# A change to a kernel

A Trainium2 kernel in Tile. Each change is traced through the code before it is run; then its result is given, and at the end why.

## The inputs

From the reference program:

~~~python
D_MODEL = 1024
BATCH = 1
SEQ = 2048
DEPTH = 1
D_MIX = 2 * D_MODEL
D_ATT = D_MIX // 2
ATT_HEAD_DIM = 64
ATT_HEADS = D_ATT // ATT_HEAD_DIM
ATT_STEPS = 128
DILATIONS = (1, 4, 16)
D_SSM = D_MIX - D_ATT
SSM_HEAD_DIM = 64
SSM_HEADS = D_SSM // SSM_HEAD_DIM
SSM_GROUPS = 2
SSM_STATE = 128
CONV_WIDTH = 4
CHUNK = 128
D_CONV = D_SSM + 2 * SSM_GROUPS * SSM_STATE
D_IN_PROJ = 4 * D_ATT + D_SSM + D_CONV + SSM_HEADS
SPLITS = (D_ATT, 2 * D_ATT, 3 * D_ATT, 4 * D_ATT, 4 * D_ATT + D_SSM, 4 * D_ATT + D_SSM + D_CONV)
NORM_EPS = 1e-5
kernel_name = 'hybrid_dilated_attn_ssd_block'
_drawn_inputs = setup_inputs
def setup_inputs(seed: int = 0) -> dict:
    key = jax.random.key(seed)
    ks = jax.random.split(key, 14)
    beta = (8.0 * DEPTH) ** -0.25
    f32 = jnp.float32
    x = jax.random.normal(ks[0], (BATCH, SEQ, D_MODEL), f32)
    col_scale = np.ones((D_IN_PROJ,), np.float32)
    col_scale[2 * D_ATT:3 * D_ATT] = beta
    col_scale[4 * D_ATT + D_SSM:4 * D_ATT + 2 * D_SSM] = beta
    w_in = jax.random.normal(ks[1], (DEPTH, D_MODEL, D_IN_PROJ), f32) * (D_MODEL ** -0.5) * jnp.asarray(col_scale)
    conv_w = jax.random.normal(ks[2], (DEPTH, CONV_WIDTH, D_CONV), f32) * (CONV_WIDTH ** -0.5)
    conv_b = 0.02 * jax.random.normal(ks[3], (DEPTH, D_CONV), f32)
    dt0 = jnp.exp(jax.random.uniform(ks[4], (DEPTH, SSM_HEADS), f32, math.log(1e-3), math.log(1e-1)))
    dt_bias = dt0 + jnp.log(-jnp.expm1(-dt0))
    a_log = jnp.log(jax.random.uniform(ks[5], (DEPTH, SSM_HEADS), f32, 1.0, 16.0))
    d_skip = 1.0 + 0.1 * jax.random.normal(ks[6], (DEPTH, SSM_HEADS), f32)
    att_norm_g = 1.0 + 0.1 * jax.random.normal(ks[7], (DEPTH, D_ATT), f32)
    ssm_norm_g = 1.0 + 0.1 * jax.random.normal(ks[8], (DEPTH, D_SSM), f32)
    w_out = jax.random.normal(ks[9], (DEPTH, D_MIX, D_MODEL), f32) * (D_MIX ** -0.5) * beta
    ln_g = 1.0 + 0.1 * jax.random.normal(ks[10], (DEPTH, D_MODEL), f32)
    ln_b = 0.02 * jax.random.normal(ks[11], (DEPTH, D_MODEL), f32)
    return {'x': x, 'w_in': w_in, 'conv_w': conv_w, 'conv_b': conv_b, 'dt_bias': dt_bias,
            'a_log': a_log, 'd_skip': d_skip, 'att_norm_g': att_norm_g, 'ssm_norm_g': ssm_norm_g,
            'w_out': w_out, 'ln_g': ln_g, 'ln_b': ln_b}
def setup_inputs(seed=0):
    import zlib
    import numpy as np
    out = dict(_drawn_inputs(seed))
    spreads = {}
    factors = {'conv_b': 3.806, 'ln_b': 2.849, 'd_skip': 2.683}
    for name, (base, spread) in spreads.items():
        noise = np.random.default_rng([zlib.crc32(name.encode()), seed]).standard_normal(out[name].shape)
        drawn = base * np.exp(spread * noise) if base else spread * noise
        out[name] = __import__('jax').numpy.asarray(drawn.astype(out[name].dtype))
    for name, factor in factors.items():
        out[name] = (out[name] * factor).astype(out[name].dtype)
    return out
~~~

## The kernel

This version passes the check below. Parts that the changes do not touch are left out, as marked.

~~~python
from contextlib import ExitStack
import numpy as np
import concourse.bass as bass
import concourse.tile as tile
from concourse import mybir
from concourse._compat import with_exitstack
F32 = mybir.dt.float32
F32R = mybir.dt.float32r
AF = mybir.ActivationFunctionType
OP = mybir.AluOpType
PSUM = bass.MemoryType.PSUM
DRAM = bass.MemoryType.DRAM
S = 2048
D = 1024
NR = 16
NJ = 128
BIG = 1.0e30
EPS = 1e-5
RR = [4 * (r % 4) + r // 4 for r in range(NR)]
OPTS = dict(schedule_with_timeline_sim=True)
ALPHA = float(np.float32(2.0 ** 0.25))
@with_exitstack
def hybrid_layer(ctx, tc, xT, xc, w52, wv, convw, convb, dtb, alog, dskp, gcol, wout,
                 lng, lnb, tabs, cst, out):
    nc = tc.nc
    def dap(t, off, ap):
        return bass.AP(tensor=t.tensor, offset=t.offset + off, ap=ap)
    ORDER = [*range(8, 16), *range(8)]
    consts = ctx.enter_context(tc.tile_pool(name="consts", bufs=1))
    dram = ctx.enter_context(tc.tile_pool(name="scr", bufs=1, space=DRAM))
    def dtile(name, shape):
        return dram.tile(shape, F32, name=name, tag=name)
# ... lines 33 to 53 left out
    ident = consts.tile([128, 128], F32, name="ident")
    one = consts.tile([128, 1], F32, name="one")
    nc.gpsimd.memset(one, 1.0)
    epst = consts.tile([128, 1], F32, name="epst")
    nc.gpsimd.memset(epst, EPS)
    gc = consts.tile([128, 16], F32, name="gc")
    def evac(i, o, a):
        if i % 2:
            nc.vector.tensor_copy(o, a)
        else:
            nc.scalar.copy(o, a)
    LEFT = ("B11", "T1", "B21", "T2", "B22", "T4", "T3")
    with ExitStack() as c1:
        sm = c1.enter_context(tc.tile_pool(name="sm", bufs=1))
        pp = c1.enter_context(tc.tile_pool(name="pp", bufs=5, space=PSUM))
        ss = c1.enter_context(tc.tile_pool(name="ss", bufs=3, space=PSUM))
        tri = sm.tile([128, 128], F32, name="tri")
        cw = sm.tile([128, 12, 4], F32, name="cw")
        cb = sm.tile([128, 12], F32, name="cb")
        dsk = sm.tile([128, 8], F32, name="dsk")
        def sums_load(pool, p, k):
            r = [pool.tile([128, 1024], F32, name="st", bufs=4 if p == 0 else 2) for _ in range(2)]
            for h in range(2):
                kk = k + 4 * h
                nc.sync.dma_start(r[h], xT[kk * 128:(kk + 1) * 128, p * 1024:(p + 1) * 1024])
            return r
        def sums_part(pool, p, k, r, c):
            b11, b12, b21, b22 = r[0][:, 0:512], r[0][:, 512:1024], r[1][:, 0:512], r[1][:, 512:1024]
            nm, o, a, b = (("T1", b11, b12, b11), ("T3", b12, b22, b12), ("T2", b22, b22, b11),
                           ("T4", b21, b22, b21))[c]
            nc.vector.tensor_tensor(o, a, b, op=OP.subtract)
            t = pool.tile([128, 2, 512], F32R, name="to", bufs=6 if p == 0 else 2)
            nc.scalar.copy(t[:, 0], o)
            nc.vector.tensor_tensor(t[:, 1], o, t[:, 0].bitcast(F32), op=OP.subtract)
            nc.sync.dma_start(dap(d_T[p, nm], k * 512, [[2048, 128], [128 * 2048, 2], [1, 512]]), t.bitcast(F32))
        def split_w(e, hf, raw, t, store=True):
            g = gc[:, e:e + 1]
            nc.scalar.activation(t[:, 0], raw, AF.Copy, scale=g)
            nc.vector.scalar_tensor_tensor(t[:, 1], raw, g, t[:, 0].bitcast(F32), op0=OP.mult, op1=OP.subtract)
            put_w = lambda queue: queue.dma_start(d_wo[e][:, :, hf * 512:hf * 512 + 512], t.bitcast(F32))
            if store:
                put_w(nc.sync)
            else:
                after(2, lambda: put_w(nc.gpsimd))
        with tc.tile_pool(name="ts", bufs=1, reuse_waits="tile") as ts, \
                tc.tile_pool(name="xp", bufs=1, reuse_waits="tile") as xp, \
                tc.tile_pool(name="vp", bufs=1, side="right", reuse_waits="tile") as vp:
            xh, xl = [[None, None] for k in range(8)], [[None, None] for k in range(8)]
            for i in range(2):
                for k in range(8):
                    xh[k][i] = xp.tile([128, 1024], F32R, name=f"xh{k}_{i}")
                    xl[k][i] = xp.tile([128, 1024], F32R, name=f"xl{k}_{i}")
            vw = {}
            COLS = ((0, 256), (256, 256), (512, 256), (768, 272))
            def load_v(pc, k):
                c0, w = COLS[pc]
                vh, vl = [vp.tile([128, 272], F32R, name=f"v{p}{k}")[:, 0:w] for p in "hl"]
                raw = vp.tile([128, 272], F32, name="vraw", bufs=5)[:, 0:w]
                nc.sync.dma_start(raw, wv[:, k, c0:c0 + w])
                nc.scalar.copy(vh, raw)
                nc.gpsimd.tensor_tensor(vl, raw, vh.bitcast(F32), op=OP.subtract)
                vw[k] = (vh, vl)
            def v_mm(ps, pc, r, k):
                s = slice(r % 8 * NJ, r % 8 * NJ + NJ)
                h, l = xh[k][r // 8][:, s], xl[k][r // 8][:, s]
                ps = ps[:, 0:COLS[pc][1]]
                nc.tensor.matmul(ps, h, vw[k][0], start=(k == 0), stop=False)
                nc.tensor.matmul(ps, h, vw[k][1], start=False, stop=False)
                nc.tensor.matmul(ps, l, vw[k][0], start=False, stop=(k == 7))
            vts = {}
            dtj = vp.tile([128, 256], F32, name="dtj")
            def v_out(ps, pc, r):
                c0, w = COLS[pc][0], 256
                if pc == 3:
                    nc.vector.tensor_copy(dtj[:, 16 * r:16 * r + 16], ps[:, w:w + 16])
                r4, s4 = r // 4, r % 4
                if s4 == 0:
                    vts[0] = vp.tile([128, 4, 256], F32, name="vt", bufs=2)
                vt = vts[0]
                evac(r, vt[:, s4, :], ps[:, 0:w])
                if s4 == 3:
                    nc.sync.dma_start(dap(d_v[0], r4 * 4 * 128 * D + c0, [[D, 128], [128 * D, 4], [1, w]]), vt)
            def load_x(k, i):
                st = ts.tile([128, 1024], F32, name="st", bufs=4)
                for s in [slice(0, 512), slice(512, 1024)] if k == i == 0 else [slice(0, 1024)]:
                    nc.sync.dma_start(st[:, s], xT[k * 128:(k + 1) * 128, i * 1024:(i + 1) * 1024][:, s])
                    nc.scalar.copy(xh[k][i][:, s], st[:, s])
                    nc.vector.tensor_tensor(xl[k][i][:, s], st[:, s], xh[k][i].bitcast(F32)[:, s],
                                            op=OP.subtract)
            def quarters(p):
                for k in range(4):
                    for nm, kk, s in (("B11", k, 0), ("B21", k + 4, 0), ("B22", k + 4, 512)):
                        for a, x in enumerate((xh, xl)):
                            nc.sync.dma_start(d_T[p, nm][a][:, k], x[kk][p].bitcast(F32)[:, s:s + 512])
            for pc in range(4):
                for i in range(2):
                    pst = [pp.tile([128, 512], F32, name="pp") for _ in range(5)]
                    pst += [ss.tile([128, 512], F32, name="ss") for _ in range(3)]
# ... lines 152 to 174 left out
                if pc > 1:
                    for e in range(4 * pc - 8, 4 * pc - 4):
                        raw = ts.tile([128, 1024], F32, name="st", bufs=4)
                        nc.sync.dma_start(raw, wout[e * 128:(e + 1) * 128])
                        for hf in range(2):
                            split_w(e, hf, raw[:, 512 * hf:512 * hf + 512],
                                    ts.tile([128, 2, 512], F32R, name="to", bufs=6))
            nc.sync.dma_start(d_dt.rearrange("j r h -> j (r h)"), dtj)
        wp = c1.enter_context(tc.tile_pool(name="wp", bufs=7, reuse_waits="tile"))
        wr = c1.enter_context(tc.tile_pool(name="wr", bufs=7, reuse_waits="tile"))
        tp = c1.enter_context(tc.tile_pool(name="tp", bufs=1, reuse_waits="tile"))
        ev = c1.enter_context(tc.tile_pool(name="ev", bufs=6, reuse_waits="tile"))
        def token_side(p):
            T = []
            def step(nm):
                def f():
                    T.append([tp.tile([128, 4, 512], F32R, name=f"T{nm}{x}") for x in "hl"])
                    for a, t in enumerate(T[-1]):
                        nc.gpsimd.dma_start(t.rearrange("p k t -> p (k t)"),
                                            d_T[p, nm][a].rearrange("p k t -> p (k t)"))
                return f
            return T, [step(nm) for nm in LEFT]
        def column_load(ct0, ct1, queue=nc.gpsimd, part=False):
            q = {}
            def load(nm, ct, h):
                q[nm] = wr.tile([128, 4, 128], F32, name="wr")
                queue.dma_start(q[nm], w52[ct][:, 4 * h:4 * h + 4, :])
            def first():
                q["S1"] = wr.tile([128, 4, 128], F32, name="wr")
                load("A11", ct0, 0)
            if part:
                return q, [lambda: load("A11", ct0, 0), lambda: load("A12", ct0, 1), lambda: load("A22", ct1, 1)]
            return q, [first, lambda: load("A12", ct0, 1), lambda: load("A22", ct1, 1), lambda: load("A21", ct1, 0)]
        SUMS = (1, 3, 4, 6)
        def column_side(q, save=None):
            W = []
            tt = lambda o, a, b, op=OP.subtract: nc.vector.tensor_tensor(q[o], q[a], q[b], op=op)
            def slot():
                W.append(wp.tile([128, 2, 4, 128], F32R, name="w"))
            def two(i, nm):
                t = W[i]
                nc.scalar.copy(t[:, 0], q[nm])
                nc.gpsimd.tensor_tensor(t[:, 1], q[nm], t[:, 0].bitcast(F32), op=OP.subtract)
                if save is not None and i in SUMS:
                    nc.sync.dma_start(d_wc[save, i], t.bitcast(F32).rearrange("p a k c -> p (a k c)"))
            def sums():
                tt("S1", "A21", "A22", OP.add)
                tt("A21", "A11", "A21")
# ... lines 223 to 227 left out
        def column_reload(u, q):
            W = []
            def step(i):
                t = wp.tile([128, 2, 4, 128], F32R, name="w")
                if i in SUMS:
                    nc.gpsimd.dma_start(t.rearrange("p a k c -> p (a k c)"), d_wc[u, i])
                else:
                    nm = {0: "A11", 2: "A12", 5: "A22"}[i]
                    nc.scalar.copy(t[:, 0], q[nm])
                    nc.gpsimd.tensor_tensor(t[:, 1], q[nm], t[:, 0].bitcast(F32), op=OP.subtract)
                W.append(t)
            return W, [lambda: None] + [lambda i=i: step(i) for i in range(7)]
        later, count = {}, [0]
        def after(n, f):
            later.setdefault(count[0] + n, []).append(f)
        def flush():
            while later.get(count[0]):
                later[count[0]].pop(0)()
            count[0] += 1
        def products(W, T, fin, to=None):
            def mm(ps, i, start=True):
                w, (th, tl) = W[i], T[i]
                for k in range(4):
                    nc.tensor.matmul(ps, w[:, 0, k], th[:, k], start=start and k == 0, stop=False,
                                     skip_group_check=not start)
                    nc.tensor.matmul(ps, w[:, 0, k], tl[:, k], start=False, stop=False,
                                     skip_group_check=not start)
                    nc.tensor.matmul(ps, w[:, 1, k], th[:, k], start=False, stop=(k == 3),
                                     skip_group_check=not start)
            def keep(ps):
                e = ev.tile([128, 512], F32, name="ev")
                nc.scalar.copy(e, ps)
                return e
            def put(ci, q, a, e, op=OP.add):
                if to:
                    v = lambda x: x.rearrange("p (s j) -> p s j", j=NJ)
                    nc.vector.tensor_tensor(to(ci, q), v(a), v(e), op=op)
                else:
                    nc.vector.tensor_tensor(e, a, e, op=op)
                after(1, lambda: fin(ci, q, e))
            pa, pd, pc, pb = [pp.tile([128, 512], F32, name="pp") for _ in range(4)]
# ... lines 269 to 290 left out
        def fin_z(p, i):
            def f(ci, q, e):
                nc.scalar.activation(e, e, AF.Silu)
                s = 512 * (2 * p + q)
                nc.sync.dma_start(d_za[i + ci][:, s:s + 512], e)
            return f
        def fin_qk(p, i, scale):
            dh, dl = (d_kh, d_kl) if scale == 1.0 else (d_qh, d_ql)
            def f(ci, q, e):
                hi = ev.tile([128, 512], F32R, name="ev")
                nc.scalar.activation(hi, e, AF.Copy, scale=scale)
                nc.vector.scalar_tensor_tensor(e, e, scale, hi.bitcast(F32), op0=OP.mult, op1=OP.subtract)
                s = slice(512 * (2 * p + q), 512 * (2 * p + q) + 512)
                nc.sync.dma_start(dh[i + ci][:, s], hi.bitcast(F32))
                nc.sync.dma_start(dl[i + ci][:, s], e)
            return f
        def fin_zs(p, i):
            t = cp.tile([128, 16, 2, 8, 8], F32, name="ez", bufs=1)
            def f(ci, q, e):
                nc.scalar.activation(t[:, :, ci, 4 * q:4 * q + 4].rearrange("p n r j -> p r n j"),
                                     e.rearrange("p (r n j) -> p r n j", r=4, j=8), AF.Silu)
                if (ci, q) == (1, 0):
                    nc.sync.dma_start(dap(d_zs[i // 4], 256 * p + i % 4 * 64,
                                          [[512, 128], [128 * 512, 16], [1, 128]]),
                                      t.rearrange("p n c r j -> p n (c r j)"))
            return f
        def fin_u(i):
            def f(ci, q, e):
                nc.sync.dma_start(d_cu[i + ci][:, q], e)
            return f
        def conv_tile(i, U):
            u = cp.tile([128, 19, NJ], F32, name="U", bufs=2)
            for tb in range(2):
                nc.gpsimd.dma_start(u[:, 3 + tb:19:4, :], d_cu[i][:, tb].rearrange("p (s j) -> p s j", j=NJ))
            nc.gpsimd.dma_start(u[:, 0, 1:NJ], d_cu[i][:, 1, 3 * NJ:4 * NJ - 1])
            nc.gpsimd.memset(u[:, 0:3, 0:1], 0.0)
            U.append(u)
        def conv_fin(i, U):
            def f(ci, q, e):
                nc.vector.tensor_copy(U[ci][:, 1 + q, 1:NJ], U[ci][:, 17 + q, 0:NJ - 1])
                if (ci, q) in ((1, 0), (0, 1)):
                    for n, g in enumerate(conv_steps(U[ci], i + ci)):
                        after((0, 1, 2, 3, 5)[n] + 4 * ci, g)
            return f
        def conv_steps(U, i):
            acc = []
            def first():
                acc.append(cp.tile([128, NR, NJ], F32, name="acc", bufs=1))
                nc.scalar.activation(acc[0], U[:, 0:16, :], AF.Copy, scale=cw[:, i, 0:1])
            def tap(j):
                return lambda: nc.vector.scalar_tensor_tensor(acc[0], U[:, j:j + 16, :], cw[:, i, j:j + 1], acc[0],
                                                              op0=OP.mult, op1=OP.add)
# ... lines 343 to 356 left out
        dts = sm.tile([128, 16, 16], F32, name="dts")
        cs = sm.tile([128, 16, 16], F32, name="cs")
        een = sm.tile([128, 16, 16], F32, name="een")
        dec = sm.tile([128, 16, 16], F32, name="dec")
        def decays(dp):
            ones = dp.tile([128, 128], F32, name="ones")
            nc.gpsimd.memset(ones, 1.0)
            dtbt = dp.tile([128, 16], F32, name="dtbt")
            nc.sync.dma_start(dtbt, dtb)
            al = dp.tile([128, 16], F32, name="al")
            nc.sync.dma_start(al, alog)
            bb = lambda a: a[:, None, :].to_broadcast([128, 16, 16])
            v3 = lambda a: a.rearrange("p (n h) -> p n h", h=16)
            xr = dp.tile([128, 16, 16], F32, name="xr")
            for r in range(NR):
                nc.sync.dma_start(xr[8 * r:8 * r + 8], dap(d_dt, r * 16, [[256, 8], [2048, 16], [1, 16]]))
            yield
            nc.vector.tensor_tensor(xr, xr, bb(dtbt), op=OP.add)
            u = dp.tile([128, 16, 16], F32, name="u")
            nc.scalar.activation(u, xr, AF.Abs)
            nc.scalar.activation(u, u, AF.Exp, scale=-1.0)
            z = dp.tile([128, 16, 16], F32, name="z")
            nc.vector.tensor_scalar(z, u, 2.0, None, op0=OP.add)
            nc.vector.reciprocal(z, z)
            nc.vector.tensor_tensor(z, z, u, op=OP.mult)
            z2 = dp.tile([128, 16, 16], F32, name="z2")
            nc.vector.tensor_tensor(z2, z, z, op=OP.mult)
            h = dp.tile([128, 16, 16], F32, name="h")
            nc.vector.tensor_scalar(h, z2, 2.0 / 17, 2.0 / 15, op0=OP.mult, op1=OP.add)
            for m in (13, 11, 9, 7, 5, 3, 1):
                nc.vector.tensor_tensor(h, h, z2, op=OP.mult)
                nc.vector.tensor_scalar(h, h, 2.0 / m, None, op0=OP.add)
            nc.vector.tensor_tensor(h, h, z, op=OP.mult)
            nc.vector.tensor_scalar(xr, xr, 0.0, None, op0=OP.max)
            nc.vector.tensor_tensor(dts, xr, h, op=OP.add)
            nc.scalar.activation(al, al, AF.Exp)
            nc.vector.tensor_scalar(al, al, -1.0, None, op0=OP.mult)
            adt = dp.tile([128, 16, 16], F32, name="adt")
            nc.vector.tensor_tensor(adt, dts, bb(al), op=OP.mult)
            yield
            pc = ss.tile([128, 512], F32, name="ss")
            a2 = adt.rearrange("p n h -> p (n h)")
            nc.tensor.matmul(pc[:, 0:256], tri, a2, start=True, stop=True)
            nc.tensor.matmul(pc[:, 256:512], ones, a2, start=True, stop=True)
            nc.vector.tensor_copy(cs, v3(pc[:, 0:256]))
            nc.vector.tensor_tensor(een, v3(pc[:, 256:512]), cs, op=OP.subtract)
            nc.scalar.activation(een, een, AF.Exp)
            nc.scalar.activation(dec, v3(pc[:, 256:512]), AF.Exp)
            yield
            pt2 = ss.tile([128, 512], F32, name="ss")
            for i in range(2):
                nc.tensor.transpose(pt2[:, i * 128:(i + 1) * 128],
                                    cs.rearrange("p n h -> p (n h)")[:, i * 128:(i + 1) * 128], ident)
            cst2 = dp.tile([128, 2, 128], F32, name="cst2")
            nc.vector.tensor_copy(cst2, pt2[:, 0:256].rearrange("p (i l) -> p i l", l=128))
            nc.sync.dma_start(dap(d_cs, 0, [[128, 128], [128 * 128, 2], [1, 128]]), cst2)
        def copy_v(d, b):
            o = (b % 4 * 512 + b // 4 * 32, 8 * b)[d - 1]
            nc.gpsimd.dma_start(d_v[d][b], dap(d_v[0], o * D, [[128 * D, (4, 16)[d - 1]], [D, (32, 8)[d - 1]], [1, D]]))
        b64 = lambda a, n, g: a[:, n, 8 * g:8 * g + 8][:, :, None].to_broadcast([128, 8, 64])
        h64 = lambda a: a.rearrange("p (h e) -> p h e", e=64)
        v4 = lambda a: a.rearrange("p (c l) -> p c l", l=128)
        def ssd_load(n, g):
            A = dict(n=n, g=g)
            A["csb"] = csb = sd.tile([128, 8, 128], F32, name="csb", bufs=1)
            A["xs"] = xs = sd.tile([128, 4, 128], F32, name="xs", bufs=2)
            nc.scalar.dma_start(xs, d_xs[g][n])
            A["bc"] = bc = sd.tile([128, 2, 128], F32, name="bc", bufs=2)
            nc.scalar.dma_start(bc, d_bc[g][:, n])
            nc.scalar.dma_start(csb, dap(d_cs, (n * 16 + g * 8) * 128, [[0, 128], [128, 8], [1, 128]]))
            return A
        def ssd1(A):
            n, g, xs, bc, csb = [A[k] for k in ("n", "g", "xs", "bc", "csb")]
            px = ss.tile([128, 512], F32, name="ss")
            for c in range(4):
                nc.tensor.transpose(px[:, c * 128:(c + 1) * 128], xs[:, c, :], ident)
            A["xdt"] = xdt = sd.tile([128, 512], F32, name="xdt")
            nc.vector.tensor_tensor(h64(xdt), h64(px), b64(dts, n, g), op=OP.mult)
            A["pb"] = pb = ss.tile([128, 512], F32, name="ss")
            nc.tensor.transpose(pb[:, 0:128], bc[:, 0, :], ident)
            nc.tensor.matmul(pb[:, 128:256], bc[:, 0, :], bc[:, 1, :], start=True, stop=True)
            if n < 15:
                A["bs"] = bs = [sd.tile([128, 128], F32R, name=f"bs{p}", bufs=2) for p in "hl"]
                nc.scalar.copy(bs[0], pb[:, 0:128])
                A["xde"] = xde = sd.tile([128, 512], F32, name="xde")
                nc.gpsimd.tensor_tensor(h64(xde), h64(xdt), b64(een, n, g), op=OP.mult)
            A["mt"] = mt = sd.tile([128, 8, 128], F32, name="mt")
            for h in range(8):
                nc.scalar.activation(mt[:, h, :], csb[:, h, :], AF.Relu, scale=-1.0,
                                     bias=cs[:, n, 8 * g + h:8 * g + h + 1])
        def ssd2(A):
            n, g, csb, mt, pb = [A[k] for k in ("n", "g", "csb", "mt", "pb")]
            nc.scalar.activation(mt, mt, AF.Exp, scale=-1.0)
            nc.vector.tensor_tensor(pb[:, 256:384], pb[:, 128:256], tri, op=OP.mult)
            if n < 15:
                nc.vector.tensor_tensor(A["bs"][1], pb[:, 0:128], A["bs"][0].bitcast(F32), op=OP.subtract)
            nc.vector.tensor_tensor(mt, mt, pb[:, 256:384][:, None, :].to_broadcast([128, 8, 128]), op=OP.mult)
            if n < 15:
                A["xds"] = xds = [sd.tile([128, 512], F32R, name=f"xde{p}") for p in "hl"]
                nc.scalar.copy(xds[0], A["xde"])
                nc.gpsimd.tensor_tensor(xds[1], A["xde"], xds[0].bitcast(F32), op=OP.subtract)
            if n:
                A["e2"] = e2 = sd.tile([128, 4, 128], F32, name="e2")
                ce = csb.rearrange("p (q a) l -> p q a l", a=2)
                for a in range(2):
                    nc.scalar.activation(e2[64 * a:64 * a + 64], ce[64 * a:64 * a + 64, :, a, :], AF.Exp)
        def ssd3(A):
            g = A["g"]
            A["xd"] = xd = sd.tile([128, 4, 128], F32, name="xd")
            A["zt"] = zt = sd.tile([128, 2, 4, 64], F32, name="zt", bufs=1)
            nc.scalar.dma_start(zt, d_zs[g][A["n"]])
        def ssd4(A):
            n, g, xdt, mt, xd = [A[k] for k in ("n", "g", "xdt", "mt", "xd")]
            if n:
                po = ss.tile([128, 512], F32, name="ss")
                for c in range(4):
                    nc.tensor.matmul(po[:, c * 128:(c + 1) * 128], H[g][:, c * 128:(c + 1) * 128],
                                     A["bc"][:, 1, :], start=True, stop=True)
                y = sd.tile([128, 4, 128], F32, name="y")
                nc.vector.tensor_tensor(y, v4(po), A["e2"], op=OP.mult)
                if n < 15:
                    nc.gpsimd.tensor_tensor(h64(H[g]), h64(H[g]), b64(dec, n, g), op=OP.mult)
            pd = ss.tile([128, 512], F32, name="ss")
            for h in range(8):
                a = h % 2
                nc.tensor.matmul(pd[64 * a:64 * a + 64, (h // 2) * 128:(h // 2) * 128 + 128],
                                 xdt[:, h * 64:h * 64 + 64], mt[:, h, :], start=True, stop=True)
            for c in range(4):
                nc.vector.scalar_tensor_tensor(xd[:, c], A["xs"][:, c], dsk[:, 4 * g + c:4 * g + c + 1],
                                               pd[:, 128 * c:128 * c + 128], op0=OP.mult, op1=OP.add)
            if n:
                nc.gpsimd.tensor_tensor(xd, xd, y, op=OP.add)
        def ssd5(A):
            n, g, xd, zt = [A[k] for k in ("n", "g", "xd", "zt")]
            if n < 15:
                bs, xds = A["bs"], A["xds"]
                pst = ss.tile([128, 512], F32, name="ss")
                for i, (a, b) in enumerate(((0, 0), (0, 1), (1, 0))):
                    nc.tensor.matmul(pst, bs[a], xds[b], start=(i == 0), stop=(i == 2))
                if n:
                    nc.vector.tensor_tensor(H[g], H[g], pst, op=OP.add)
                else:
                    nc.vector.tensor_copy(H[g], pst)
            yz = xd.rearrange("p c (h l) -> p c h l", h=2)
            nc.vector.tensor_tensor(yz, yz, zt.rearrange("p h c l -> p c h l"), op=OP.mult)
            nc.sync.dma_start(d_us[g][n], xd)
        def ssd6(A):
            n, g, xd = A["n"], A["g"], A["xd"]
            if n < 4:
                yh, yl = [sd.tile([128, 512], F32R, name=f"xde{p}") for p in "hl"]
                y1 = xd.rearrange("p c l -> p (c l)")
                nc.scalar.copy(yh, y1)
                nc.vector.tensor_tensor(yl, y1, yh.bitcast(F32), op=OP.subtract)
                for p, t in enumerate((yh, yl)):
                    nc.sync.dma_start(d_uh[g][n][:, p], v4(t.bitcast(F32)))
        conv, zs = [("c", i) for i in range(0, 12, 2)], [("s", i) for i in range(0, 8, 2)]
        rest = []
        for i in range(0, 8, 2):
            rest += [("q", i), ("k", i), ("z", i)]
        one_ = [x for i in range(4) for x in (conv[i], zs[i])]
        jobs = [(0, x) for x in one_ + conv[4:]]
        jobs += [(1, x) for x in one_ + [conv[4], rest[0], conv[5]] + rest[1:]]
        jobs += [(2, x) for x in rest]
        base = {"c": 40, "s": 32, "q": 0, "k": 8, "z": 24}
        cts = [(base[k] + i, base[k] + i + 1) for _, (k, i) in jobs]
        T, steps = token_side(0)
        q, steps_ = column_load(*cts[0])
        for f in steps_:
            f()
        W, prep = column_side(q)
        for f in prep[:4]:
            f()
        for f in steps:
            f()
        for f in prep[4:]:
            f()
        q, steps_ = column_load(*cts[1])
        for f in steps_:
            f()
        units = [(n, g) for n in range(16) for g in range(2)]
        spots = [7 * 23 + 63 * i // 13 if i < 13 else 7 * 32 + 4 * (i - 13) for i in range(32)]
        SSD, sd, H, q2, U2, Un = {}, None, None, None, None, None
        def ssd_plan():
            nonlocal sd, H
            cps.close()
            sd = c1.enter_context(tc.tile_pool(name="sd", bufs=1, side="right", reuse_waits="tile"))
            H = [sd.tile([128, 512], F32, name=f"H{g}") for g in range(2)]
            def load(i):
                SSD[i] = ssd_load(*units[i])
            for i, at in enumerate(spots):
                n0 = at - count[0]
                after(n0 - 3, lambda i=i: load(i))
                for d, f in ((0, ssd1), (1, ssd2), (2, ssd3), (3, ssd4), (4, ssd5), (5, ssd6)):
                    after(n0 + d, lambda i=i, f=f: f(SSD[i]))
        cps = ExitStack()
        cp = cps.enter_context(tc.tile_pool(name="cpa", bufs=1, side="right", reuse_waits="tile"))
        E = mybir.EngineType
        with tc.manual_schedule(engines={E.PE, E.DVE, E.Activation, E.Pool}):
            sub = ExitStack()
            dps = decays(sub.enter_context(tc.tile_pool(name="dtp", bufs=1, side="right", reuse_waits="tile")))
            next(dps)
            def wout_load(j):
                raw = sums.tile([128, 512], F32, name="woraw", bufs=3)
                nc.scalar.dma_start(raw, wout[j // 2 * 128:j // 2 * 128 + 128, j % 2 * 512:j % 2 * 512 + 512])
                after(3, lambda: split_w(j // 2, j % 2, raw, sums.tile([128, 2, 512], F32R, name="wot", bufs=4), False))
            for j in range(16):
                later.setdefault(7 * 5 + 1 + 5 * j // 3, []).append(lambda j=j: wout_load(16 + j))
            for j in range(32):
                later.setdefault(4 * j + 3, []).append(lambda j=j: copy_v(1 + j // 16, j % 16))
            sums = sub.enter_context(tc.tile_pool(name="sums", bufs=1, side="right", reuse_waits="tile"))
            raws = {0: sums_load(sums, 1, 0)}
            for m, (ph, (kind, i)) in enumerate(jobs):
                p = ph % 2
                nT = T
                if m + 1 < len(jobs):
                    ph2 = jobs[m + 1][0]
                    if ph2 == 2 and ph2 == ph:
                        nW, prep = column_reload(m + 1 - 32, q)
                    else:
                        u = rest.index(jobs[m + 1][1]) if ph2 == 1 and jobs[m + 1][1] in rest[1:] else None
                        nW, prep = column_side(q, u)
                    for j, f in enumerate(prep):
                        after(j, f)
                    if ph2 != ph:
                        nT, steps = token_side(ph2 % 2)
                        for j in range(7):
                            after(j, steps[j])
                if m + 2 < len(jobs):
                    q2, steps_ = column_load(*cts[m + 2], nc.scalar, m + 2 > 32)
                    for n, f in zip((3, 4, 6, 7), steps_):
                        after(n, f)
                if 10 < m + 1 < len(jobs) and jobs[m + 1][1][0] == "c":
                    Un = [None]
                    after(6, lambda i=jobs[m + 1][1][1], U=Un: (U.clear(), conv_tile(i, U)))
                to = None
                if kind == "c" and p == 0:
                    fin = fin_u(i)
                elif kind == "c":
                    U, U2 = U2 or [], None
                    if not U:
                        after(0, lambda i=i, U=U: conv_tile(i, U))
                    after(4, lambda i=i, U=U: conv_tile(i + 1, U))
                    to = lambda ci, q, U=U: U[ci][:, 5 + q:19:4, :]
                    fin = conv_fin(i, U)
                elif kind == "s":
                    fin = fin_zs(p, i)
                elif kind == "z":
                    fin = fin_z(p, i)
                else:
                    fin = fin_qk(p, i, -0.125 if kind == "q" else 1.0)
                if m == 22:
                    after(3, ssd_plan)
                if 1 <= m < 5:
                    for c in range(4):
                        after(1 + c, lambda c=c, k=m - 1: sums_part(sums, 1, k, raws[k], c))
                    if m < 4:
                        after(5, lambda k=m: raws.__setitem__(k, sums_load(sums, 1, k)))
                U2, Un = Un, None
                products(W, T, fin, to)
                W, T, q = nW, nT, q2
                if m in (1, 2, 3):
                    next(dps, None)
                if m == 4:
                    sub.close()
                    sums = sub.enter_context(tc.tile_pool(name="wo", bufs=1, side="right", reuse_waits="tile"))
                if m == 9:
                    sub.close()
                    cps.close()
                    cp = cps.enter_context(tc.tile_pool(name="cpb", bufs=1, side="right", reuse_waits="tile"))
            while any(later.values()):
                flush()
    with ExitStack() as c2:
        qk = [c2.enter_context(tc.tile_pool(name="qk0", bufs=1, side="right", reuse_waits="tile"))]
        qq = c2.enter_context(tc.tile_pool(name="qq", bufs=1, side="right", reuse_waits="tile"))
        qk.append(c2.enter_context(tc.tile_pool(name="qk1", bufs=1, side="right", reuse_waits="tile")))
        stp = c2.enter_context(tc.tile_pool(name="stp", bufs=2, side="right", reuse_waits="tile"))
        cm_ = c2.enter_context(tc.tile_pool(name="cm", bufs=1, side="right", reuse_waits="tile"))
        psN = c2.enter_context(tc.tile_pool(name="psN", bufs=2, space=PSUM, reuse_waits="tile"))
        io = c2.enter_context(tc.tile_pool(name="io", bufs=1, reuse_waits="tile"))
        psS = c2.enter_context(tc.tile_pool(name="psS", bufs=4, space=PSUM, reuse_waits="tile"))
        psT = c2.enter_context(tc.tile_pool(name="psT", bufs=2, space=PSUM, reuse_waits="tile"))
        f2 = lambda a: a.rearrange("p r j -> p (r j)")
        f4 = lambda a: a.rearrange("p a b j -> p (a b j)")
        def load_pair(pr):
            A = {"pr": pr, "num": [], "tab": {}, "v": {}, "q": {0: []}, "k": []}
            A["st"] = stp.tile([128, 192], F32, name="st")
            return A
        def load_qk(A):
            pr = A["pr"]
            for x, src, to in (("qh", d_qh, A["q"][0]), ("kh", d_kh, A["k"]),
                               ("ql", d_ql, A["q"][0]), ("kl", d_kl, A["k"])):
                t = (qq if x[0] == "q" else qk[pr % 2]).tile([128, NR, NJ], F32R, name=x, bufs=1)
                nc.gpsimd.dma_start(f2(t), src[pr])
                to.append(t)
        def load_dil(A, d):
            pr = A["pr"]
            tb = A["tab"][d] = io.tile([128, 2, (128, 256, 256)[d]], F32, name=f"tb{d}", bufs=1)
            c0 = (512, 256, 0)[d]
            nc.sync.dma_start(tb, tabs[2 * pr:2 * pr + 2, :, c0:c0 + tb.shape[2]].rearrange("h p c -> p h c"))
            v = A["v"][d] = io.tile([128, 16, 128], F32, name="v", bufs=3)
            nc.gpsimd.dma_start(v, d_v[d][:, :, pr * 128:pr * 128 + 128].rearrange("b p e -> p b e"))
        def stat(A, k, d, h, blk):
            kh = 2 * k + h
            if d == 0:
                c = kh * 16 + blk
            elif d == 1:
                c = 64 + blk // 4 * 16 + kh * 4 + blk % 4
            else:
                c = 128 + kh * 16 + blk
            return A["st"][:, c:c + 1]
        def permute(A, d):
            A["q"][d] = []
            for src in A["q"][0]:
                t, qi = io.tile([128, 16, 128], F32R, name="qp", bufs=4), src.bitcast(F32)
                for i in range(4):
                    if d == 1:
                        nc.gpsimd.tensor_copy(
                            t.rearrange("p (n b) (s j) -> p b s n j", b=4, s=4)[:, i],
                            qi.rearrange("p (b s) (n j) -> p b s n j", b=4, n=4)[:, i])
                    else:
                        nc.gpsimd.tensor_copy(
                            t.rearrange("p n (r j) -> p n r j", j=8)[:, 4 * i:4 * i + 4],
                            qi.rearrange("p r (n j) -> p n r j", j=8)[:, 4 * i:4 * i + 4])
                A["q"][d].append(t)
        def first(d, qd, b):
            return d == 0 or qd == 0 and (d == 1 or b == 0)
        def scores(A, d, qd, half):
            P = io.tile([128, 2, 2, 256], F32, name="P", bufs=3)
            tab = A["tab"][d]
            sp = [psS.tile([128, 512], F32, name="S") for h in range(2)]
            for b in range(2):
                bq = 2 * half + b
                blk = 4 * qd + bq
                w = 128 if first(d, qd, bq) else 256
                if d == 0:
                    kv = lambda t: t[:, blk, :]
                    ov = lambda a: a
                elif d == 1:
                    kv = lambda t: t[:, 4 * bq:4 * bq + 4, 32 * qd + 32 - w // 4:32 * qd + 32].rearrange(
                        "p s (h j) -> p s h j", j=32)
                    ov = lambda a: a.rearrange("p (h s j) -> p s h j", s=4, j=32)
                else:
                    kv = lambda t: t[:, :, 8 * blk + 8 - w // 16:8 * blk + 8].rearrange(
                        "p r (h j) -> p r h j", j=8)
                    ov = lambda a: a.rearrange("p (h r j) -> p r h j", r=16, j=8)
                for m, (x, y) in enumerate(((0, 0), (0, 1), (1, 0))):
                    for h in range(2):
                        hr = slice(64 * h, 64 * h + 64)
                        nc.tensor.matmul(ov(sp[h][:, 256 * b:256 * b + w]), A["q"][d][x][hr, blk],
                                         kv(A["k"][y][hr]), start=(m == 0), stop=(m == 2))
            for h in range(2):
                for b in range(2):
                    blk = 4 * qd + 2 * half + b
                    f = first(d, qd, 2 * half + b)
                    w = 128 if f else 256
                    c0 = 256 * b
                    nc.vector.tensor_tensor_reduce(P[:, h, b, 256 - w:256], sp[h][:, c0:c0 + w],
                                                   tab[:, h, tab.shape[2] - w:], 1.0, 3.0e38,
                                                   OP.add, OP.min, accum_out=stat(A, 0, d, h, blk))
            for h in range(2):
                for b in range(2):
                    blk = 4 * qd + 2 * half + b
                    w = 128 if first(d, qd, 2 * half + b) else 256
                    p = P[:, h, b, 256 - w:256]
                    nc.scalar.activation(p, p, AF.Exp, bias=stat(A, 0, d, h, blk), scale=-1.0,
                                         accum_out=stat(A, 1, d, h, blk))
            return P
        def transposes(d, qd, half, P):
            pts = {}
            for which in (0, 1):
                bl = [b for b in range(2) if which or not first(d, qd, 2 * half + b)]
                if not bl:
                    continue
                tp = psT.tile([128, 2, 2, 128], F32, name="T")
                for h in range(2):
                    for b in bl:
                        nc.tensor.transpose(tp[:, h, b], P[:, h, b, 128 * which:128 * which + 128], ident)
                pt = io.tile([128, 2, 2, 128], F32, name="PT", bufs=4)
                nc.vector.tensor_copy(pt[:, :, bl[0]:2], tp[:, :, bl[0]:2])
                pts[which] = pt
            return pts
        def values(A, d, qd, half, pts):
            if half == 0:
                if qd == 0:
                    A["num"].append(cm_.tile([128, NR, NJ], F32, name="num", bufs=6))
                A["N"] = psN.tile([128, 512], F32, name="N")
            nm, num, v = A["N"], A["num"][d], A["v"][d]
            for b in range(2):
                bq = 2 * half + b
                blk = 4 * qd + bq
                f = first(d, qd, bq)
                kb = blk - 4 if d == 1 else blk - 1
                for k, which in ((blk, 1),) if f else ((kb, 0), (blk, 1)):
                    for h in range(2):
                        nc.tensor.matmul(nm[64 * h:64 * h + 64, bq * 128:bq * 128 + 128],
                                         v[:, k, 64 * h:64 * h + 64], pts[which][:, h, b],
                                         start=(f or not which), stop=bool(which))
            if half == 1:
                if d == 0:
                    nc.scalar.copy(f2(num[:, 4 * qd:4 * qd + 4, :]), nm)
                elif d == 1:
                    nc.scalar.copy(num.rearrange("p (b s) j -> p b s j", b=4)[:, :, :, 32 * qd:32 * qd + 32],
                                   nm.rearrange("p (b s j) -> p b s j", b=4, s=4))
                else:
                    nc.scalar.copy(num.rearrange("p r (n j) -> p n r j", j=8)[:, 4 * qd:4 * qd + 4],
                                   nm.rearrange("p (b r j) -> p b r j", b=4, r=16))
        def statistics(A, part):
            pr, st, dst = A["pr"], A["st"], d_st[A["pr"]]
            w = (128, 64)[part]
            ps = psN.tile([128, 512], F32, name="N")
            nc.tensor.transpose(ps[0:w, 0:128], st[:, 128 * part:128 * part + w], ident)
            t = cm_.tile([128, 128], F32, name="sT", bufs=1)
# ... lines 769 to 778 left out
        def gather(A):
            cm = A["cm"] = cm_.tile([128, 3, 2, 32], F32, name="cm")
            nc.sync.dma_start(cm, dap(d_st[A["pr"]], 0, [[32, 128], [2 * S, 6], [1, 32]]))
        def weights(A, part):
            m_, s_ = A["cm"][:, :, 0], A["cm"][:, :, 1]
            if part == 0:
                mm = A["mm"] = cm_.tile([128, 32], F32, name="mm")
# ... lines 786 to 797 left out
        def combine(A, d):
# ... lines 799 to 804 left out
            if d < 3:
                wb = cm_.tile([128, NR, NJ], F32, name="wb", bufs=3)
# ... lines 807 to 810 left out
                if d == 2 and last:
                    for i in range(4):
                        u7.append(io.tile([128, 2, 2, 128], F32, name="PT", bufs=4).rearrange("p a b t -> p (a b) t"))
# ... lines 814 to 821 left out
            zt = cm_.tile([128, NR, NJ], F32, name="wb", bufs=3)
            nc.sync.dma_start(f2(zt), d_za[pr])
            u = f2(cm_.tile([128, NR, NJ], F32, name="wb", bufs=3))
# ... lines 825 to 830 left out
        def big(name, dt=F32R):
            pool, n = ring[name]
            return f2(pool.tile([128, NR, NJ], dt, name=name.split("_")[0], bufs=n))
        def load_w(e, name):
            t = big(name)
            nc.gpsimd.dma_start(t, d_wo[e].rearrange("p a c -> p (a c)"))
            W[e] = t[:, 0:D], t[:, D:2 * D]
        def row():
            return f4(io.tile([128, 2, 2, 256], F32, name="P", bufs=3))
        def part(t, a):
            return t[:, a * D:a * D + D].rearrange("p (c t) -> p c t", t=128)
        def fetch_parts(n, br):
            t = SP[n, br] = free.pop(0) if len(free) else big(UT.pop(0))
            if br and n < 4:
                for g in range(2):
                    nc.gpsimd.dma_start(t.rearrange("p (a c t) -> p a c t", a=2, t=128)[:, :, 4 * g:4 * g + 4],
                                        d_uh[g][n])
        def fetch_raw(n, br):
            u = raw[n, br] = row().rearrange("p (c t) -> p c t", t=128)
            if br:
                for g in range(2):
                    (nc.gpsimd if n < 2 else nc.sync).dma_start(u[:, 4 * g:4 * g + 4], d_us[g][n])
            else:
                nc.sync.dma_start(u[:, 0:7], d_ua[n])
        def split(n, br, cs=slice(0, 8)):
            if br and n < 4:
                return
            u, t = raw[n, br], SP[n, br]
            if not br and cs.stop == 8:
                nc.vector.tensor_copy(u[:, 7, :], u7[n // 4][:, n % 4])
            nc.scalar.copy(part(t, 0)[:, cs], u[:, cs])
            nc.vector.tensor_tensor(part(t, 1)[:, cs], u[:, cs], part(t, 0)[:, cs].bitcast(F32), op=OP.subtract)
        def squares(n, br):
            u = raw.pop((n, br))
            nc.scalar.activation(u, u, AF.Square)
            sr[n, br] = f2(io.tile([128, 2, 256], F32, name="tb1", bufs=1))[:, 0:128]
            nc.vector.tensor_reduce(sr[n, br], u.rearrange("p c t -> p t c"), axis=mybir.AxisListType.X, op=OP.add)
        def residual(n):
            o = O[n] = os_[n // 2][:, n % 2 * D:n % 2 * D + D] if n < 4 else O.pop(n - 4)
            (nc.gpsimd if n < 2 else nc.sync).dma_start(o, xc[n * 128:(n + 1) * 128, :])
            nc.scalar.activation(o, o, AF.Copy, scale=ALPHA)
        raw, sr = {}, {}
        UT = ["num", "num", "qp"]
        banks = [("S", psS), ("S", psS), ("S", psS), ("S", psS), ("T", psT), ("T", psT)]
        def product(n, br):
# ... lines 876 to 878 left out
            for hf in range(2):
                s = slice(hf * 512, hf * 512 + 512)
                name, pool = banks[0]
                banks.append(banks.pop(0))
                ps = pool.tile([128, 512], F32, name=name)
                for e in range(8):
# ... lines 885 to 887 left out
                    nc.tensor.matmul(ps, ul[:, e, :], wh, start=False, stop=(e == 7))
                pss.append(ps)
                if hf == 0:
                    pn = psN.tile([128, 512], F32, name="N")
                    nc.tensor.matmul(pn[:, 0:1], sr.pop((n, br)), one, start=True, stop=True)
            free.append(t)
            return pss, pn
        def add(n, br, pss, pn):
            r = small[:, 8 * n + br:8 * n + br + 1]
            nc.scalar.activation(r, pn[:, 0:1], AF.Sqrt, bias=epst, scale=1.0 / D)
            nc.vector.reciprocal(r, r)
            o = O[n]
            for hf in range(2):
                s = slice(hf * 512, hf * 512 + 512)
                nc.vector.scalar_tensor_tensor(o[:, s], pss[hf], r, o[:, s], op0=OP.mult, op1=OP.add)
# ... lines 903 to 924 left out
        def gate(d, eng):
            num = f2(pairs[7]["num"][d])
            eng.tensor_tensor(num, num, zt7, op=OP.mult)
        O = {}
# ... lines 929 to 931 left out
        TA = 2
        E = mybir.EngineType
        with tc.manual_schedule(engines={E.PE, E.DVE, E.Activation, E.Pool}):
# ... lines 935 to 989 left out
            A = pairs[7]
            small = stp.tile([128, 192], F32, name="st")
# ... lines 992 to 1041 left out
    def fill(lo, hi, qpos, kpos, dil):
        steps = qpos[:, None] - kpos[None, :]
        ok = (steps >= 0) & (steps <= 128)
        dist = (steps * dil).astype(np.float32)
        for h in range(16):
            t[h, :, lo:hi] = np.where(ok, slopes[h] * dist, np.float32(BIG))
# ... lines 1048 to 1054 left out
def _consts():
    c = np.zeros((128, 256), np.float32)
    p = np.arange(128)
    tl = 16 * (p % 8) + np.array(RR)[p // 8]
    c[:, 0:128] = np.eye(128)
    c[:, 128:256] = tl[:, None] <= tl[None, :]
    return c
def _arrays(x, w_in, conv_w, conv_b, dt_bias, a_log, d_skip, att_norm_g, ssm_norm_g, w_out, ln_g, ln_b):
    A = {}
# ... lines 1064 to 1081 left out
def kernel(**inputs):
# ... lines 1083 to 1086 left out
    args = [nc.dram_tensor(n, a.shape, mybir.dt.from_np(a.dtype), kind="ExternalInput").ap()
            for n, a in arrays.items()]
    args.append(nc.dram_tensor("out_0_dram", (S, D), F32, kind="ExternalOutput").ap())
# ... lines 1090 to 1095 left out
~~~

## The check

Each version is built for the chip and then run in the instruction-level simulator with its race detector on. The run must end, and the outputs must be finite and agree with the reference within bounds. A version can fail by a data race, a semaphore race, a deadlock, NaN or inf, wrong values, a read of memory that it has not written, or a refusal by the build. The simulator fills memory that was never written with NaN and refuses most reads of bytes that still belong to an earlier tile. Tile gives a tile its slot at its first write; tiles of one tag take their slots in the order in which the code first writes them, while other ready work may be reordered; a deadlock over slots is found when the kernel is built. The race detector takes semaphore waits and drains, with what follows from them, as order. Queue order serves between TensorE's matmuls and transposes, except in the row-tile case below; on another engine it does not order a compute instruction's write after an earlier compute instruction's read, whatever the distance. It also counts as data races, when nothing orders them, two engines on one PSUM bank and 32-partition quadrant, reads included; two matmuls from different row tiles of one tiling mode into one bank and quadrant; and two Pool instructions in which different Q7 cores both read or both write the same 16 partitions, the cores being counted from each operand's start partition. A wait on an engine's compute instruction covers its earlier compute instructions. Most reads of SBUF or PSUM bytes last written under another tensor's name are refused, padding included.

## Change 1, to the kernel above

~~~diff
--- before.py
+++ after.py
@@ -560,9 +560,9 @@
                 nc.scalar.dma_start(raw, wout[j // 2 * 128:j // 2 * 128 + 128, j % 2 * 512:j % 2 * 512 + 512])
                 after(3, lambda: split_w(j // 2, j % 2, raw, sums.tile([128, 2, 512], F32R, name="wot", bufs=4), False))
             for j in range(16):
-                later.setdefault(7 * 5 + 1 + 5 * j // 3, []).append(lambda j=j: wout_load(16 + j))
+                later.setdefault(35 + 13 * j // 10, []).append(lambda j=j: wout_load(16 + j))
             for j in range(32):
-                later.setdefault(4 * j + 3, []).append(lambda j=j: copy_v(1 + j // 16, j % 16))
+                later.setdefault(4 * j + (3 if j < 13 else 25), []).append(lambda j=j: copy_v(1 + j // 16, j % 16))
             sums = sub.enter_context(tc.tile_pool(name="sums", bufs=1, side="right", reuse_waits="tile"))
             raws = {0: sums_load(sums, 1, 0)}
             for m, (ph, (kind, i)) in enumerate(jobs):
~~~

### Trace

1. The diff, hunk by hunk.
- `wout_load` key changes from `36 + 5*j//3` to `35 + 13*j//10`, for 16 calls. It touches tags `woraw` (`bufs=3`) and `wot` (`bufs=4`), pool variable `sums`, the Activation DMA queue and `d_wo[8..15]`.
- `copy_v` key stays `4*j + 3` for j<13 and becomes `4*j + 25` for j=13..31. It touches DRAM tiles `d_v[0]`, `d_v[1]`, `d_v[2]` and the Pool queue.

2. The keys by hand. Old: 36, 37, 39, 41, 42, 44, 46, ..., 61 for j=15. New: 35, 36, 37, 38, 40, 41, 42, 44, 45, 46, 48, 49, 50, 51, 53, 54. Old spacing over three loads is 5. New spacing is mostly 4, but 3 from j=0 to 3 (35 to 38) and from j=10 to 13 (48 to 51).

3. Is key 35 early enough to meet the old `sums` pool? The body of `products` is partly left out, so the number of flushes per job is not printed. `spots` uses `7 * 23` for the SSD start, and `m == 22` calls `after(3, ssd_plan)`, which fits seven per job. Jobs 0 to 4 then use keys 0..34. `if m == 4:` closes `sub` and opens pool "wo" with count at 35, and key 35 runs in job 5. The lambda reads `sums` at call time, so it gets "wo". On that count this closes.

4. Does the pool outlive its users? The last load is at 54, its split at 57, and `after(2, ...)` puts the store at 59. `sub.close()` for `m == 9` comes at 70. Closed, with more room than the old 66.

5. Old contents under "wo": the last `sums_part` is queued by job 4 at 28 + 1 + 3 = 32, and `decays` ends with the `next` after job 3. All those accesses precede key 35 in the code, so waiting for them points backwards only.

6. Slots of `woraw`. The load is `raw = sums.tile([128, 512], F32, name="woraw", bufs=3)` and then `nc.scalar.dma_start(raw, ...)`. The readers are in `split_w`, run by `after(3, ...)`: `nc.scalar.activation(t[:, 0], raw, ...)` and the Vector `scalar_tensor_tensor`. Loads 0, 1 and 2 at 35, 36, 37 fill the three slots. Load 3 at 38 needs slot 0, free only after split 0. Split 0 is queued from count 35, so its key is also 38. Which of the two comes first in step 38?

7. `flush` runs `later[count[0]].pop(0)()`, first in, first out. The load lambdas are appended by the setup loop, before any job runs. Split 0 is appended to the same list by `after` when load 0 runs at count 35. So `later[38]` holds load 3 ahead of split 0. This does not depend on the flushes per job, since both keys are counted in the same unit.

8. What follows on Activation: everything runs inside `tc.manual_schedule(engines={E.PE, E.DVE, E.Activation, E.Pool})`, so Activation keeps code order. Its stream has the DMA of load 3, then split 0's `activation`. The DMA's first write needs slot 0, whose release needs that `activation` and the Vector read. The Trainium skill's DMA page says that a semaphore wait happens on the issuing sequencer before dispatch, so Activation stands at the DMA. Split 0's `activation` is behind it, and the Vector instruction reads `t[:, 0]`, which that `activation` writes. The cycle is closed.

9. Was the old order free of it? Old load 3 was at 41 and split 0 at 39, with every distance 5 against 3. Yes. In the new order a middle trip, load 4 at 40 against split 1 at 39, is right. Load 13 at 51 against split 10 at 51 repeats the fault.

10. `wot`, four slots: split j allocates at L(j)+3 and its store goes on the Pool queue two steps later. Split 4 at 43 needs split 0's store, at 40. Split 14 at 56 needs split 10's, at 53. Closed.

11. `copy_v`: j=13 moves to 77 and j=31 to 149. `jobs` has 10+22+12=44 entries, about 308 steps, so all run before `load_dil` reads `d_v[d]`. `d_v[0]` is written in the first phase. No slot is involved, and the DRAM tiles are tracked. Closed.

12. Weighing: the second hunk is sound, as is the earlier start. The `woraw` ring has a certain cycle at j=3, met when the schedule is built. The forecast is a deadlock over slots; the remaining doubt is whether the fixed order covers DMA triggers on Activation.

Verdict before the run: it deadlocks (chance of passing: 7 in 100).

### Result

The version deadlocked.

~~~text
DeadlockException: Deadlock detected!
Tile woraw_3472 (needed by I-3473, InstDMACopy from kernel.py::560) is waiting for a slot of tag 'woraw' (without tag= or offset=, a tile's tag is its name) of pool 'wo' (bufs=3); all of that tag's slots are held by woraw_3405, woraw_3429, woraw_3450.
If the tiles on a line above must be live at the same time, raise bufs= for their tag or give some of them another tag.
  line 1090, in kernel: with tile.TileContext(nc, **OPTS) as tc:
~~~

## Trying a fix

Steps 6 to 8 found this fault: `woraw_3472` is the fourth load, at 38, and `woraw_3405`, `woraw_3429` and `woraw_3450` hold the three slots of pool 'wo'. The `35 + 13 * j // 10` line must leave four steps between a load and the third after it.

~~~diff
--- before.py
+++ after.py
@@ -561,5 +561,5 @@
                 after(3, lambda: split_w(j // 2, j % 2, raw, sums.tile([128, 2, 512], F32R, name="wot", bufs=4), False))
             for j in range(16):
-                later.setdefault(35 + 13 * j // 10, []).append(lambda j=j: wout_load(16 + j))
+                later.setdefault(35 + 4 * j // 3, []).append(lambda j=j: wout_load(16 + j))
             for j in range(32):
                 later.setdefault(4 * j + (3 if j < 13 else 25), []).append(lambda j=j: copy_v(1 + j // 16, j % 16))
~~~

Load j now comes exactly four steps after load j-3, so its split, three steps after that load, precedes the reuse at every j. The keys run 35, 36, 37, 39 to 55. The last store, at 60, precedes the close at 70, and `wot` stays ordered. No space is added. What remains is a fault in the moved `copy_v` calls or in the earlier start, hidden so far; both look sound, so a pass is likely. Chance of passing: 90 in 100.

The patched version passed the check.

The run confirms that the four-step spacing clears the slot cycle at both places. It was not run on a chip. The patch cures the fault and gives up only packing: the last load is at 55 instead of 54. The new `copy_v` keys and the start at 35 passed with it, and neither was tested alone. The forecast's close at 70 rests on flushes per job, which left-out lines hold. That the waiting tile is the fourth load is likely, since the message does not number the loads.

## Why change 1 failed

A ring of three needs the load three later to follow the split in the fixed order. This comes from `bufs=3`, the first-in, first-out list in `flush`, and `tc.manual_schedule`, which holds Activation's DMA triggers to code order too. The original keys, 36, 37, 39, 41, protected these lines: every load came two steps after the split that frees its slot.

On a chip. The build stops while the instructions are being ordered, so no program exists and nothing reaches a chip.

The trace in hindsight. Steps 6 to 8 decided the forecast and hold. Step 9's repeat, load 13 against split 10, was never reached in the failing version, because the build stops earlier. The patched version's keys 48, 49 and 51 for j=10, 11 and 12, then 52 for j=13, remove it too, with split 10 at 51.

Step 3 rested on left-out flushes per job; the pool 'wo' in the message confirms which pool the loads met. The result settles the closing doubt: a DMA trigger on Activation is held to the fixed order. The patched version keeps the new `copy_v` keys.

To carry over. When load keys of a ring with n buffers are packed closer and a manual schedule holds the engine that triggers the loads and also reads them, check that load j+n comes after the delayed reader of load j in the code's order; on equal keys that order is the one in which the callbacks were appended.
